# Filler matrix products on the tensor engine in the layer prologues and the attention loop, plus a re-indexed key-load wait

A Trainium2 kernel in raw Bass, reviewed for correctness before it was run.

## The reference

~~~python
import math
import jax, jax.numpy as jnp
from jax import lax
import numpy as np
D_MODEL = 1024
BATCH = 1
SEQ = 1024
DEPTH = 2
DEC_BATCH = 1
DEC_SEQ = 32
PAST_LEN = 128
CHUNK = 64
N_META = 16
HEAD_DIM = 64
N_HEADS = 8
N_KV_HEADS = 2
N_GROUPS = N_HEADS // N_KV_HEADS
IDX_HEADS = 4
IDX_DIM = 64
ROT_DIM = HEAD_DIM // 4
ROPE_THETA = 500000.0
CONV_DIM = D_MODEL // 2
CONV_WIDTH = 3
D_FF = 4 * D_MODEL
TOPK_MAX = 256
Q_BLOCK = 128
EPS = 1e-6
Q_COLS = N_HEADS * HEAD_DIM
KV_COLS = N_KV_HEADS * HEAD_DIM
END_Q = Q_COLS
END_K = END_Q + KV_COLS
END_V = END_K + KV_COLS
END_IQ = END_V + IDX_HEADS * IDX_DIM
END_IK = END_IQ + IDX_DIM
END_IW = END_IK + IDX_HEADS
END_CB = END_IW + CONV_DIM
END_CC = END_CB + CONV_DIM
END_CX = END_CC + CONV_DIM
END_GA = END_CX + D_MODEL
D_IN = END_GA + D_MODEL
kernel_name = "hybrid_dsa_shortconv_stream_step"
def rms_norm(x, g):
    xf = x.astype(jnp.float32)
    y = xf * lax.rsqrt(jnp.mean(xf * xf, axis=-1, keepdims=True) + EPS)
    return (y * g.astype(jnp.float32)).astype(x.dtype)
def rope(x, pos):
    half = ROT_DIM // 2
    inv = jnp.exp(-math.log(ROPE_THETA) * jnp.arange(half, dtype=jnp.float32) * (2.0 / ROT_DIM))
    ang = pos.astype(jnp.float32)[:, None] * inv[None, :]
    cos = jnp.cos(ang)[None, :, None, :]
    sin = jnp.sin(ang)[None, :, None, :]
    xr = x[..., :ROT_DIM].astype(jnp.float32)
    x1, x2 = xr[..., :half], xr[..., half:]
    rot = jnp.concatenate([x1 * cos - x2 * sin, x2 * cos + x1 * sin], axis=-1).astype(x.dtype)
    return jnp.concatenate([rot, x[..., ROT_DIM:]], axis=-1)
def dsa_attend(q, qi, wi, q_chunk, k, v, ki, key_chunk, topk):
    f32 = jnp.float32
    s = jnp.einsum('bqhd,bld->bqhl', qi.astype(f32), ki.astype(f32)) * (IDX_DIM ** -0.5)
    score = jnp.einsum('bqh,bqhl->bql', wi.astype(f32), jax.nn.relu(s))
    adm = key_chunk[None, :] <= q_chunk[:, None]
    score = jnp.where(adm[None], score, -jnp.inf)
    _, idx = lax.top_k(score, topk)
    valid = key_chunk[idx] <= q_chunk[None, :, None]
    kg = jax.vmap(lambda kb, ib: kb[ib])(k, idx)
    vg = jax.vmap(lambda vb, ib: vb[ib])(v, idx)
    logits = jnp.einsum('bqhgd,bqkhd->bqhgk', q.astype(f32), kg.astype(f32)) * (HEAD_DIM ** -0.5)
    logits = jnp.where(valid[:, :, None, None, :], logits, -jnp.inf)
    p = jax.nn.softmax(logits, axis=-1)
    o = jnp.einsum('bqhgk,bqkhd->bqhgd', p, vg.astype(f32))
    return o.astype(q.dtype)
def sparse_attention(q, qi, wi, q_chunk, k, v, ki, key_chunk, topk):
    B, L = q.shape[0], q.shape[1]
    if L <= Q_BLOCK:
        return dsa_attend(q, qi, wi, q_chunk, k, v, ki, key_chunk, topk)
    nb = -(-L // Q_BLOCK)
    pad = nb * Q_BLOCK - L
    def blocks(a):
        a = jnp.pad(a, [(0, 0), (0, pad)] + [(0, 0)] * (a.ndim - 2))
        a = a.reshape((B, nb, Q_BLOCK) + a.shape[2:])
        return jnp.moveaxis(a, 1, 0)
    qc = jnp.pad(q_chunk, (0, pad), mode='edge').reshape(nb, Q_BLOCK)
    out = lax.map(lambda xs: dsa_attend(xs[0], xs[1], xs[2], xs[3], k, v, ki, key_chunk, topk),
                  (blocks(q), blocks(qi), blocks(wi), qc))
    out = jnp.moveaxis(out, 0, 1).reshape((B, nb * Q_BLOCK) + out.shape[3:])
    return out[:, :L]
def token_mixers(h, pos, q_chunk, key_chunk, k_past, v_past, ki_past, conv_past,
                 w_in, conv_w, w_attn_out, w_conv_out, w_o, topk):
    B, L, _ = h.shape
    z = h @ w_in
    q, k, v, qi, ki, wi, cb, cc, cx, ga, gb = jnp.split(
        z, [END_Q, END_K, END_V, END_IQ, END_IK, END_IW, END_CB, END_CC, END_CX, END_GA], axis=-1)
    q = rope(q.reshape(B, L, N_HEADS, HEAD_DIM), pos).reshape(B, L, N_KV_HEADS, N_GROUPS, HEAD_DIM)
    k_new = rope(k.reshape(B, L, N_KV_HEADS, HEAD_DIM), pos)
    v_new = v.reshape(B, L, N_KV_HEADS, HEAD_DIM)
    qi = rope(qi.reshape(B, L, IDX_HEADS, IDX_DIM), pos)
    ki_new = rope(ki[:, :, None, :], pos)[:, :, 0, :]
    wi = wi * (IDX_HEADS ** -0.5)
    k_all = jnp.concatenate([k_past, k_new], axis=1)
    v_all = jnp.concatenate([v_past, v_new], axis=1)
    ki_all = jnp.concatenate([ki_past, ki_new], axis=1)
    o = sparse_attention(q, qi, wi, q_chunk, k_all, v_all, ki_all, key_chunk, topk)
    y_a = o.reshape(B, L, Q_COLS) @ w_attn_out
    u = cc * cx
    u_pad = jnp.concatenate([conv_past, u], axis=1)
    conv = sum(conv_w[j] * u_pad[:, j:j + L] for j in range(CONV_WIDTH))
    y_b = (cb * conv) @ w_conv_out
    conv_new = u_pad[:, -(CONV_WIDTH - 1):]
    m = jax.nn.sigmoid(ga) * y_a + jax.nn.sigmoid(gb) * y_b
    return m @ w_o, k_new, v_new, ki_new, conv_new
def trunk_layer(x, pos, q_chunk, key_chunk, k_past, v_past, ki_past, conv_past, gains,
                w_in, conv_w, w_attn_out, w_conv_out, w_o, w_up, w_down, topk):
    a, k_new, v_new, ki_new, conv_new = token_mixers(
        rms_norm(x, gains[0]), pos, q_chunk, key_chunk, k_past, v_past, ki_past, conv_past,
        w_in, conv_w, w_attn_out, w_conv_out, w_o, topk)
    x = x + rms_norm(a, gains[1])
    f = jnp.square(jax.nn.relu(rms_norm(x, gains[2]) @ w_up)) @ w_down
    x = x + rms_norm(f, gains[3])
    return x, k_new, v_new, ki_new, conv_new
def setup_inputs(seed: int = 0) -> dict:
    key = jax.random.key(seed)
    ks = jax.random.split(key, 16)
    f32 = jnp.float32
    def nrm(k, shape, scale):
        return jax.random.normal(k, shape, f32) * scale
    return {
        "x_prompt": nrm(ks[0], (BATCH, SEQ, D_MODEL), 1.0),
        "x_sample": nrm(ks[1], (DEC_BATCH, DEC_SEQ, D_MODEL), 1.0),
        "cache_k": nrm(ks[2], (DEPTH, DEC_BATCH, PAST_LEN, N_KV_HEADS, HEAD_DIM), 1.0),
        "cache_v": nrm(ks[3], (DEPTH, DEC_BATCH, PAST_LEN, N_KV_HEADS, HEAD_DIM), 1.0),
        "cache_kidx": nrm(ks[4], (DEPTH, DEC_BATCH, PAST_LEN, IDX_DIM), 1.0),
        "state_conv": nrm(ks[5], (DEPTH, DEC_BATCH, CONV_WIDTH - 1, CONV_DIM), 1.0),
        "meta_tokens": nrm(ks[6], (N_META, D_MODEL), 1.0),
        "norm_gains": 1.0 + nrm(ks[7], (DEPTH, 4, D_MODEL), 0.05),
        "w_in": nrm(ks[8], (DEPTH, D_MODEL, D_IN), D_MODEL ** -0.5),
        "conv_w": nrm(ks[9], (DEPTH, CONV_WIDTH, CONV_DIM), CONV_WIDTH ** -0.5),
        "w_attn_out": nrm(ks[10], (DEPTH, Q_COLS, D_MODEL), Q_COLS ** -0.5),
        "w_conv_out": nrm(ks[11], (DEPTH, CONV_DIM, D_MODEL), CONV_DIM ** -0.5),
        "w_o": nrm(ks[12], (DEPTH, D_MODEL, D_MODEL), D_MODEL ** -0.5),
        "w_up": nrm(ks[13], (DEPTH, D_MODEL, D_FF), D_MODEL ** -0.5),
        "w_down": nrm(ks[14], (DEPTH, D_FF, D_MODEL), D_FF ** -0.5),
    }
def reference(x_prompt, x_sample, cache_k, cache_v, cache_kidx, state_conv, meta_tokens,
              norm_gains, w_in, conv_w, w_attn_out, w_conv_out, w_o, w_up, w_down):
    B = x_prompt.shape[0]
    xp = jnp.concatenate(
        [jnp.broadcast_to(meta_tokens[None].astype(x_prompt.dtype), (B, N_META, D_MODEL)), x_prompt], axis=1)
    T = xp.shape[1]
    pos_p = jnp.arange(T, dtype=jnp.int32)
    chunk_p = jnp.where(pos_p < N_META, -1, (pos_p - N_META) // CHUNK)
    topk_p = min(TOPK_MAX, x_prompt.shape[1] // 4)
    k_empty = jnp.zeros((B, 0, N_KV_HEADS, HEAD_DIM), xp.dtype)
    ki_empty = jnp.zeros((B, 0, IDX_DIM), xp.dtype)
    conv_zero = jnp.zeros((B, CONV_WIDTH - 1, CONV_DIM), xp.dtype)
    xs = x_sample
    S = xs.shape[1]
    P = cache_k.shape[2]
    pos_s = P + jnp.arange(S, dtype=jnp.int32)
    qchunk_s = jnp.ones((S,), jnp.int32)
    kchunk_s = jnp.concatenate([jnp.zeros((P,), jnp.int32), jnp.ones((S,), jnp.int32)])
    topk_s = min(TOPK_MAX, (P + S) // 4)
    kp, vp, kip, cp = [], [], [], []
    ksl, vsl, kisl, csl = [], [], [], []
    for l in range(DEPTH):
        xp, k_n, v_n, ki_n, c_n = trunk_layer(
            xp, pos_p, chunk_p, chunk_p, k_empty, k_empty, ki_empty, conv_zero, norm_gains[l],
            w_in[l], conv_w[l], w_attn_out[l], w_conv_out[l], w_o[l], w_up[l], w_down[l], topk_p)
        kp.append(k_n); vp.append(v_n); kip.append(ki_n); cp.append(c_n)
        xs, k_n, v_n, ki_n, c_n = trunk_layer(
            xs, pos_s, qchunk_s, kchunk_s, cache_k[l], cache_v[l], cache_kidx[l], state_conv[l], norm_gains[l],
            w_in[l], conv_w[l], w_attn_out[l], w_conv_out[l], w_o[l], w_up[l], w_down[l], topk_s)
        ksl.append(k_n); vsl.append(v_n); kisl.append(ki_n); csl.append(c_n)
    y_prompt = xp[:, N_META:]
    y_sample = xs
    return (y_prompt, y_sample,
            jnp.stack(kp), jnp.stack(vp), jnp.stack(kip), jnp.stack(cp),
            jnp.stack(ksl), jnp.stack(vsl), jnp.stack(kisl), jnp.stack(csl))
_drawn_inputs = setup_inputs
def setup_inputs(seed=0):
    import zlib
    import numpy as np
    out = dict(_drawn_inputs(seed))
    spreads = {}
    factors = {}
    for name, (base, spread) in spreads.items():
        noise = np.random.default_rng([zlib.crc32(name.encode()), seed]).standard_normal(out[name].shape)
        drawn = base * np.exp(spread * noise) if base else spread * noise
        out[name] = __import__('jax').numpy.asarray(drawn.astype(out[name].dtype))
    for name, factor in factors.items():
        out[name] = (out[name] * factor).astype(out[name].dtype)
    return out
~~~

## The kernel before

This version passed the check below.

Parts that the change does not touch are left out, as marked.

~~~python
import numpy as np
import concourse.bass as bass
from concourse import mybir
from contextlib import ExitStack
F32, F32R, U32, BF16 = mybir.dt.float32, mybir.dt.float32r, mybir.dt.uint32, mybir.dt.bfloat16
I32 = mybir.dt.int32
ALU, ACT, AX = mybir.AluOpType, mybir.ActivationFunctionType, mybir.AxisListType
P = 128
D_MODEL, SEQ, DEPTH, DEC_SEQ, PAST = 1024, 1024, 2, 32, 128
CHUNK, N_META, HD, NH, NKV, NIDX, ROT = 64, 16, 64, 8, 2, 4, 16
CONV, D_FF, TOPK_P, TOPK_S, EPS = 512, 4096, 256, 40, 1e-6
GROUP = NH // NKV
KT = D_MODEL // P
META0, NEW0 = SEQ, SEQ + N_META
NTOK = SEQ + N_META + DEC_SEQ
T, NCH = 1074, 3
CW = T // NCH
PAST0, NKEY = NTOK, NTOK + PAST
SPECIAL = SEQ // P
MS = N_META + DEC_SEQ
ORDER = [SPECIAL] + list(range(SPECIAL))
ROWS = [P] * SPECIAL + [MS]
C_IK, C_K, C_V, C_IW = 768, 832, 960, 1088
QC, QG = 1092, 364
NROT = 15
NBLK = 18
NGATE, NCONV, NMERGE, NWO, NFB = 16, 12, 8, 8, 4
S_CONV, S_GATE = 0, NCONV
S_MERGE = S_GATE + NGATE
S_WO = S_MERGE + NMERGE
S_MLP = S_WO + NWO
NSLAB = S_MLP + NFB * 16
NRAW = KT + NSLAB
NDONE = NSLAB - NWO - KT
D_MLP = S_WO
EXT = [N_META + P * (i + 1) for i in range(SPECIAL)] + [MS + PAST]
RANKED = [SPECIAL] + list(range(1, SPECIAL))
SC_OFF, MB_OFF = {}, {}
# ... lines 39 to 42 left out
SC_COLS = _o
# ... lines 44 to 47 left out
MB_COLS = _o
BIG = 1e30
BITS = 31
SEARCHED = [(c, t) for c, t in enumerate(RANKED) if t not in (SPECIAL, 1)]
# ... lines 52 to 66 left out
NGRP = 9 * NKV
ROW_UNITS = [(i, g) for i in range(NGRP) for g in range(0 if EXT[ORDER[i // NKV]] <= 1024 else -1, GROUP)]
ROW_NO = {u: k for k, u in enumerate(ROW_UNITS)}
NROW = len(ROW_UNITS)
LONG = max(EXT)
PIECE = P - 8
PARTS = (0, PIECE - 1, CW - PIECE)
ITEMS = [(0, c) for c in range(NCH)] + [(j, c) for c in range(NCH) for j in range(1, KT)]
LAST = [NCH + (KT - 1) * (c + 1) - 1 for c in range(NCH)]
EVENTS = [(0, 0), (0, 1), (1, 0), (0, 2), (1, 1), (1, 2)]
SIDES = [2, 0, 1]
DOWNS = [(0, i) for i in range(NCH)] + [(j, i) for i in range(NCH) for j in range(1, KT)]
S_DOWN = S_MLP + NFB * 16 - KT
# ... lines 80 to 85 left out
CONV_STEPS = {0: (0, 0), 1: (0, 1), 4: (1, 0), 5: (1, 1), 7: (2, 0), 8: (2, 1), 11: (3, 0), 12: (3, 1)}
CONV_LOWS = {3: 0, 6: 1, 10: 2, 14: 3}
KEY_PARTS = [(META0, NTOK + PAST), (0, 2 * P), (2 * P, META0)]
# ... lines 89 to 93 left out
CONST_COLS = {"gain": DEPTH * 4 * KT, "convw": DEPTH * 3 * 4, "state": DEPTH * 4 * 2,
              "rcos": 9 * ROT, "rsin": 9 * ROT, "negk": 8, "posk": 8, "adm": EXT[SPECIAL], "ident": P}
def build(nc, d):
    ctx = ExitStack()
    with ctx:
        names = set()
        def sem(name):
            assert name not in names
            names.add(name)
            return ctx.enter_context(nc.semaphore(name))
# ... lines 104 to 118 left out
        ROW = (T * 4 + 31) // 32 * 32
# ... lines 120 to 124 left out
        X = at("X", [P, KT, T], F32, r_x)
        SC = at("SC", [P, SC_COLS], F32, r_x)
        MB = at("MB", [P, MB_COLS], BF16, r_x + SC_COLS * 4)
        r_e = r_x + SC_COLS * 4 + MB_COLS * 2 + 32
        EQ = at("EQ", [P, QC], F32, r_e)
        assert SC_COLS * 4 + MB_COLS * 2 + 32 + QC * 4 <= KT * T * 4 + 160
        GA = at("GA", [P, 2, T], F32, r_x)
        GB = at("GB", [P, 2, T], F32, r_x + 2 * ROW)
        MA = at("MA", [P, T], F32, r_x + 4 * ROW)
        MBB = at("MBB", [P, T], F32, r_x + 5 * ROW)
        MM = at("MM", [P, 2, T], F32, r_x + 6 * ROW)
# ... lines 136 to 161 left out
        AREA = [area(0, r_a, r_h), area(1, r_h, r_a)]
        PB = at("PB", [P, GROUP, LONG], F32, r_x)
# ... lines 164 to 166 left out
        V = at("V", [P, 10, NKV * HD], F32, r_q)
        IK = at("IK", [P, 2, NKEY], F32R, r_q + 10 * 256 * 4)
        SQ = at("SQ", [P, 2, T], F32, r_q)
        SS = at("SS", [P, T], F32, r_q + 2 * ROW)
        RS = at("RS", [P, T], F32, r_q + 3 * ROW)
        W = at("W", [P, 2, 2, KT, P], F32R, r_w)
        ST = at("ST", [P, NBLK, P], F32R, r_w)
        SB = at("SB", [P, QC], F32, r_w + NBLK * P * 4)
        RX = at("RX", [P, 3, QC], F32, r_w)
        assert 3 * QC * 4 <= NBLK * P * 4 + 4384
        R0 = at("R0", [P, EXT[7]], F32, r_e)
        KH = at("KH", [P, 4, P], F32R, r_w + NBLK * P * 4 + 4384)
# ... lines 179 to 181 left out
        QH = at("QH", [P, NH, P], F32R, r_m + 4160)
        PR = at("PR", [P, 3, PAST], F32, r_q + 4 * NKV * HD * 4)
        assert 4160 + 4096 <= MB_COLS * 2 and 3 * PAST <= 4 * NKV * HD
        PASS = at("PASS", [P, SC_COLS], BF16, r_q + 10 * 256 * 4)
        assert SC_COLS * 2 <= 2 * NKEY * 4
        RANK = at("RANK", [P, EXT[7]], F32, r_q + 10 * 256 * 4)
        PT = at("PT", [P, 3, 512], F32, r_q + 10 * 256 * 4)
        r_f = r_q + 10 * NKV * HD * 4
        SQE = at("SQE", [P, 2, CW], F32, r_f)
        DND = at("DND", [P, 3, PIECE], F32, r_f + 2880)
# ... lines 192 to 194 left out
        RAW = own("RAW", [P, 2, QC], F32)
        IQ = own("IQ", [P, 4, P], F32R)
        RT = own("RT", [P, 2, NROT, ROT], F32)
        WI = own("WI", [P, 2, NIDX], F32)
        CST = own("CST", [P, sum(CONST_COLS.values())], F32)
        cst, _c = {}, 0
        for k, n in CONST_COLS.items():
            cst[k] = CST[:, _c:_c + n]
            _c += n
        SQRT = own("SQRT", [P, 1], F32)
        identr = own("identr", [P, P], F32R)
        ones = own("ones", [P, P], F32)
        MEANC = own("MEANC", [P, 3, 6], F32)
        TU = own("TU", [P, 8], U32)
        TX = own("TX", [P, 8], U32)
        TC = own("TC", [P, 8], U32)
        CNT = own("CNT", [P, 8], F32)
        NEED = own("NEED", [P, 8], F32)
        LEAST = own("LEAST", [P, 3 * GROUP], F32)
        TAIL = own("TAIL", [P, GROUP], F32)
        DEN = own("DEN", [P, 3 * GROUP], F32)
        RDEN = own("RDEN", [P, 3 * GROUP], F32)
        CO = own("CO", [P, 4, 4], F32)
        TOP = own("TOP", [P, 8], F32)
        KTH = own("KTH", [P, 2], F32)
        PS = ctx.enter_context(nc.psum_tensor("PS", [P, 8, 512], F32))
        def bank(b, n=3):
            return PS[:, b:b + n, 0:CW]
        def ch(ap):
            return ap.rearrange("p (c n) -> p c n", c=NCH)
        flat = PS[:, :, :].rearrange("p b n -> p (b n)")
        inputs_in = sem("inputs_in")
        x_in = [sem("x_in%d" % i) for i in range(NCH)]
# ... lines 228 to 255 left out
        conv_tap = sem("conv_tap")
        qs_in, ks_in = [sem("qs_in0"), sem("qs_in1"), sem("qs_in2")], [sem("ks_in%d" % i) for i in range(len(KEY_PARTS))]
        logit_done, masked, tail_masked = sem("logit_done"), sem("masked"), sem("tail_masked")
        exp_done, rden_made, p_ready = sem("exp_done"), sem("rden_made"), sem("p_ready")
# ... lines 260 to 279 left out
        N_TOP = {SPECIAL: TOPK_S // 8 * 2, 1: (EXT[1] - TOPK_P) // 8 * 2 + 3}
        N_TOPK = 8 + sum(N_TOP.values()) + 8 * 7 + 1 + len(SEARCHED) * (BITS + 1) + 4 + 2 * BITS
        half_h = sem("half_h")
        STEPS = [(a, kv, kt) for a in range(9) for kv in range(NKV) for kt in range(len(key_tiles(ORDER[a])))]
        NU = len(STEPS)
        ENDS = [u + 1 for u, (_, _, kt) in enumerate(STEPS) if u + 1 == NU or STEPS[u + 1][2] == 0]
# ... lines 286 to 324 left out
        def _(g_):
            g_.memset(ones[:], 1.0).then_inc(ones_made, 1)
            g_.wait_ge(ones_made, 1)
            g_.sem_inc(raw_split, 2)
            def split(hi, lo, raw, count):
                one = ones[:, 0:1].broadcast_to(list(raw.shape))
                g_.tensor_tensor(hi, raw, one, ALU.mult).then_inc(hi_split, 1)
                g_.wait_ge(hi_split, count)
                g_.tensor_tensor(lo, raw, hi.bitcast(F32), ALU.subtract).then_inc(raw_split, 1)
            def wq_lo(l, k):
                WQ = AREA[l][0]
# ... lines 336 to 338 left out
            def edge_add(l, i, j):
                n = (l * NCH + i) * KT + j
                g_.wait_ge(sqe_made, n + 1)
                if j == 0:
                    g_.wait_ge(sumc_done, edge_no(l, 0, i))
                    g_.tensor_tensor(S0[:, :], SQE[:, 0, :], ones[:, 0:1].broadcast_to([P, CW]), ALU.mult)\
                      .then_inc(sqe_added, 1)
                else:
# ... lines 347 to 350 left out
            for l in range(DEPTH):
# ... lines 352 to 392 left out
                for c in range(NCH):
                    for j in range(KT):
# ... lines 395 to 397 left out
                        if j == 0:
                            g_.wait_ge(sumc_done, mid_no(l, EVENTS.index((0, c))) + 1)
                            g_.tensor_tensor(ss, SQD[:, 0, :], ones[:, 0:1].broadcast_to([P, CW]), ALU.mult)\
                              .then_inc(sqd_added, 1)
                        else:
# ... lines 403 to 416 left out
                if l + 1 < DEPTH:
# ... lines 418 to 420 left out
                    for k in range(1, KT):
                        wq_lo(l + 1, k)
                        for j in range(3 * k - 3, min(3 * k, KT)):
                            edge_add(l + 1, 1, j)
        @block.tensor
        def _(pe):
            def slab(l, i, s, b0, act, ks=range(KT), signal=True):
                ks = list(ks)
                for k in ks:
                    last = slab_step(s, b0, act, k, k == ks[0], k == ks[-1])
                last.then_inc(slab_done if signal else half_done, 1)
            def slab_step(s, b0, act, k, first, last):
                for w, a in ((0, 0), (0, 1), (1, 0)):
                    for c in range(NCH):
                        mm = nc.tensor.matmul(PS[:, b0 + c, 0:CW], W[:, s, w, k, :],
                                              act[:, a, k, c * CW:(c + 1) * CW],
                                              start=(first and w == 0 and a == 0), stop=(last and w == 1))
                return mm
            def item(w, bank_, j, c, act, ks, first, last):
                for k in ks:
                    for h, a in ((0, 0), (0, 1), (1, 0)):
                        mm = nc.tensor.matmul(PS[:, bank_, 0:CW], w[:, h, k, :], act[:, a, k, c * CW:(c + 1) * CW],
                                              start=(k == first and h == 0 and a == 0), stop=(k == last and h == 1))
                return mm
            def chunk_sums(l, e):
# ... lines 446 to 451 left out
                for i, o in enumerate(PARTS):
                    last = nc.tensor.matmul(PS[0:PIECE, 6, e * 3 + i:e * 3 + i + 1],
                                            SS[:, c * CW + o:c * CW + o + PIECE], ones[:, 0:1],
                                            start=True, stop=True)
                last.then_inc(sumc_done, 1)
            def chunk_broadcast(l, e):
# ... lines 458 to 460 left out
                for i, o in enumerate(PARTS):
                    last = nc.tensor.matmul(PS[:, 7, o:o + PIECE], ones[0:PIECE, :], DNC[0:PIECE, e % 2, i, :],
                                            start=True, stop=True)
                last.then_inc(rsc_bcast, 1)
            def first_slabs(act, ready, drained):
# ... lines 466 to 475 left out
                return 7 if w == 3 or i == 2 else 6
            def edge_sums(l, w, i):
                q, b = edge_no(l, w, i), edge_bank(w, i)
                if w == 3:
                    pe.wait_ge(dsq_added, (l - 1) * len(DOWNS) + (i + 1) * KT)
                    if l > 1 or i:
                        pe.wait_ge(x_edge, ((l - 1) * NCH + i) * KT)
                else:
                    pe.wait_ge(sqe_added, (l * NCH + i + 1) * KT)
                    if i:
                        pe.wait_ge(hn_made, (l * NCH + i) * KT)
                if q:
                    pe.wait_ge(meanc_made, q)
                src_ = S3[i % 2] if w == 3 else S0
                for p, o in enumerate(PARTS):
                    last = nc.tensor.matmul(PS[0:PIECE, b, p:p + 1], src_[:, o:o + PIECE], ones[:, 0:1],
                                            start=True, stop=True)
                last.then_inc(sumc_done, 1)
            def edge_broadcast(l, w, i):
                pe.wait_ge(dnc_made, edge_no(l, w, i) + 1)
                for p, o in enumerate(PARTS):
                    last = nc.tensor.matmul(PS[:, edge_bank(w, i), o:o + PIECE], ones[0:PIECE, :], DND[0:PIECE, p, :],
                                            start=True, stop=True)
                last.then_inc(rsc_bcast, 1)
            pe.wait_ge(consts_ready, 2)
            pe.wait_ge(ones_made, 1)
            for l in range(DEPTH):
                (WQ, A, ALO, CU, CY, CB, CC, GS, WR, SQC, SQD, DNC, H, HN, KS, QS, PA, O2, WD, WE) = AREA[l]
                def proj(n, ks=range(KT)):
                    if n >= 9:
                        return
                    t = ORDER[n]
                    m = ROWS[t]
                    if n and 0 in ks:
                        pe.wait_ge(sb_copied, l * 9 + n)
                    for k in ks:
                        if n == 0:
                            pe.wait_ge(hq_hi, l * NCH * KT + k + 1)
                            pe.wait_ge(hq_lo, l * NCH * KT + k + 1)
                            pe.wait_ge(raw_split, l * NRAW + k + 3)
                        if k == 0 and n in (1, 3):
                            pe.wait_ge(hq_hi, (l * NCH + (n + 3) // 2) * KT)
                            pe.wait_ge(hq_lo, (l * NCH + (n + 3) // 2) * KT)
                        for a, w in ((0, 0), (0, 1), (1, 0)):
                            for b in range(3):
                                last = nc.tensor.matmul(PS[0:m, b, 0:QG], H[:, a, k, t * P:t * P + m],
                                                        WQ[:, k, w, b * QG:(b + 1) * QG],
                                                        start=(k == 0 and w == 0 and a == 0),
                                                        stop=(k == KT - 1 and a == 1))
                    if KT - 1 in ks:
                        last.then_inc(proj_done, 1)
                def turn(n, blocks, b0, evacs):
                    m = ROWS[ORDER[n]]
                    if evacs:
                        pe.wait_ge(turned_out, l * 36 + evacs)
                    for i, blk in enumerate(blocks):
                        o = (b0 + i // 4) * 512 + (i % 4) * P
                        last = nc.tensor.matmul(flat[:, o:o + m], ST[0:m, blk, :], identr[0:m, 0:m],
                                                start=True, stop=True)
                    last.then_inc(turned, 1)
                def scores(n, h):
                    t = ORDER[n]
                    m = ROWS[t]
                    if t not in RANKED:
                        return
                    j = RANKED.index(t)
                    if h == 0:
                        pe.wait_ge(turned_out, l * 36 + 4 * n + 2)
                    if 4 * j + h:
                        pe.wait_ge(idx_relu, l * 32 + 4 * j + h)
                    for dst, key, w in pieces(t):
                        for x in range(2):
                            last = nc.tensor.matmul(flat[0:m, 2560 + dst:2560 + dst + w],
                                                    IQ[:, h, 0:m], IK[:, x, key:key + w],
                                                    start=(x == 0), stop=(x == 1))
                    last.then_inc(idx_done, 1)
                if l == 0:
                    edge_sums(0, 0, 0)
                    edge_broadcast(0, 0, 0)
                    proj(0, range(0, 4))
                    edge_sums(0, 0, 1)
                    proj(0, range(4, 6))
                    edge_broadcast(0, 0, 1)
                    proj(0, range(6, 8))
                else:
                    pe.wait_ge(ditem_drained, l * len(DOWNS))
                    proj(0, range(0, 2))
                    edge_sums(l, 3, 2)
                    edge_broadcast(l, 0, 1)
                    proj(0, range(2, 4))
                    edge_broadcast(l, 3, 2)
                    proj(0, range(4, 8))
                proj(1, range(0, 4))
                edge_sums(l, 0, 2)
                proj(1, range(4, 6))
                edge_broadcast(l, 0, 2)
                proj(1, range(6, 8))
                pe.wait_ge(past_lo, (l + 1) * 2)
                def early(i, k0, k1):
                    if k0 == 0:
                        slab_in(l, S_CONV + i)
                        if i == 0:
                            pe.wait_ge(sb_copied, (l + 1) * 9)
                        else:
                            pe.wait_ge(cc_drained, l * 4 + 1)
                    for k in range(k0, k1):
                        for w, a in ((0, 0), (0, 1), (1, 0)):
                            for c in range(NCH):
                                last = nc.tensor.matmul(bank(conv_bank(i) + c, 1)[:, 0, :], WE[i][:, w, k, :],
                                                        H[:, a, k, c * CW:(c + 1) * CW],
                                                        start=(k == 0 and w == 0 and a == 0),
                                                        stop=(k == KT - 1 and w == 1))
                    if k1 == KT:
                        last.then_inc(slab_done, 1)
                for n in range(9):
                    pe.wait_ge(st_hi, (l * 9 + n + 1) * 3)
                    pe.wait_ge(st_lo, (l * 9 + n + 1) * 3)
                    turn(n, [8, 9, 10, 11, 12, 13], 3, 4 * n)
                    proj(n + 2, range(0, 2))
                    turn(n, range(8), 3, 4 * n + 2)
                    scores(n, 0)
                    proj(n + 2, range(2, 4))
                    if n >= 7:
                        early(0, 6 * (n - 7), 6 * (n - 7) + 1)
                    turn(n, range(14, 18), 3, 4 * n + 3)
                    scores(n, 1)
                    proj(n + 2, range(4, 6))
                    if n == 7:
                        early(0, 1, 3)
                    if n == 8:
                        early(0, 7, 8)
                    scores(n, 2)
                    proj(n + 2, range(6, 8))
                    if n == 7:
                        early(0, 3, 4)
# ... lines 611 to 625 left out
                    slab(l, i, i % 2, conv_bank(i), H)
                with pe.Fori(0, NGATE // 2 - 1) as g:
                    for s in range(2):
                        slab_in(l, S_GATE + g * 2 + s)
                        pe.wait_ge(conv_drained, l * 8 + 7 + s)
                        pe.wait_ge(gates_drained, l * NGATE + g * 2 + s + 1)
                        slab(l, g, s, 3 - 3 * s, H)
                for s in range(2):
                    slab_in(l, S_GATE + NGATE - 2 + s)
                    pe.wait_ge(gates_drained, (l + 1) * NGATE - 1 + s)
                    for k in range(KT):
                        last = slab_step(s, 3 - 3 * s, H, k, k == 0, k == KT - 1)
                        if s and k in (4, 5):
                            last.then_inc(half_h, 1)
                    last.then_inc(slab_done, 1)
                pe.wait_ge(gates_drained, (l + 1) * NGATE + 2)
                pe.wait_ge(v_put, (l + 1) * 9)
                pe.wait_ge(past_in, (l + 1) * 32)
                def logits(i, g):
                    a, kv = divmod(i, NKV)
                    t = ORDER[a]
                    m, k = ROWS[t], ROW_NO[i, g]
                    if kv == 0 and (i, g - 1) not in ROW_NO:
                        if a != 2 and a < 4:
                            pe.wait_ge(ks_in[a * 2 // 3], (l + 1) * 16)
                        pe.wait_ge(qs_in[a % 3], (l * 3 + a // 3 + 1) * 16)
                    if k >= 2:
                        before, q = ROW_UNITS[k - 2]
                        if q < 0:
                            pe.wait_ge(tail_masked, (l * NKV + before % NKV + 1) * GROUP)
                        else:
                            pe.wait_ge(masked, (l * NGRP + before) * GROUP + q + 1)
                    c0 = 1024 * (k % 2)
                    if g < 0:
                        units = [(q, N_META * q, META0, N_META) for q in range(GROUP)]
                    else:
                        units = [(g, dst, key, w) for dst, key, w in row_pieces(t)]
                    for q, dst, key, w in units:
                        for x in range(2):
                            last = nc.tensor.matmul(flat[0:m, c0 + dst:c0 + dst + w],
                                                    QS[:, a % 3, GROUP * kv + q, 0:m],
                                                    KS[:, 2 * kv + x, key:key + w],
                                                    start=(x == 0), stop=(x == 1))
                    last.then_inc(logit_done, 1)
                def turn_p(u):
                    a, kv, kt = STEPS[u]
                    t, i = ORDER[a], NKV * a + kv
                    m = ROWS[t]
                    dst, _, w, _ = key_tiles(t)[kt]
                    if u >= 2:
                        pe.wait_ge(pt_made, l * NU + u - 1)
                    for g in range(GROUP):
                        if kt == 0:
                            pe.wait_ge(p_ready, (l * NGRP + i) * GROUP + g + 1)
                        last = nc.tensor.transpose(PS[0:w, 4 + u % 2, g * m:(g + 1) * m],
                                                   prob(PA, i, g)[0:m, dst:dst + w], cst["ident"][0:m, 0:m])
                    last.then_inc(turned_p, 1)
                def values(u):
                    a, kv, kt = STEPS[u]
                    t = ORDER[a]
                    m = ROWS[t]
                    _, _, w, vt = key_tiles(t)[kt]
                    pe.wait_ge(pt_made, l * NU + u + 1)
                    if kt == 0 and a > 0:
                        pe.wait_ge(o_made, (l * NGRP + NKV * (a - 1) + kv + 1) * 2)
                    nc.tensor.matmul(PS[:, 6 + kv, 0:GROUP * m], V[0:w, vt, :],
                                            PT[0:w, u % 3, 0:GROUP * m],
                                     start=(kt == 0), stop=(kt == len(key_tiles(t)) - 1))\
                        .then_inc(pv_done, 1)
                for i, g in ROW_UNITS:
                    if i < 2:
                        logits(i, g)
                turn_p(0)
                for u, (a, kv, kt) in enumerate(STEPS):
                    i, n = NKV * a + kv, len(key_tiles(ORDER[a]))
                    for j, g in ROW_UNITS:
                        if j == i + 2 and min(max(g, 0), n - 1) == kt:
                            logits(j, g)
                    if u + 1 < NU:
# ... lines 705 to 845 left out
        def _(act):
# ... lines 847 to 856 left out
            def edge_root(l, w, i):
                mean_root(edge_no(l, w, i), PS[0:PIECE, 7 if w == 3 or i == 2 else 6, 0:3])
            def edge_squares(l, i, js):
                for j in js:
# ... lines 861 to 870 left out
            def h_rows(l, i, js):
                H, HN = AREA[l][12:14]
# ... lines 873 to 894 left out
            act.wait_ge(inputs_in, 16)
            copy(identr[:], cst["ident"][:]).then_inc(consts_ready, 1)
            for s_ in (gates_drained, up_drained):
                act.sem_inc(s_, 2)
            for s_ in (gates_stored[0], gates_stored[1], conv_out):
                act.sem_inc(s_, 16)
            nc.scalar.activation(SQRT[:, :], cst["ident"][:, 0:1], ACT.Sqrt)
            edge_squares(0, 0, range(KT))
            wq_high(0, range(1))
# ... lines 904 to 916 left out
            for l in range(DEPTH):
# ... lines 918 to 929 left out
                def copy_out(n):
# ... lines 931 to 934 left out
                    if n:
# ... lines 936 to 938 left out
                        act.wait_ge(v_put, nn)
                    copy(SB[0:m, :].rearrange("p (b c) -> p b c", b=3), PS[0:m, 0:3, 0:QG])\
                        .then_inc(sb_copied, 1)
                def put_v(n):
# ... lines 943 to 970 left out
                def cc_copy(j):
                    act.wait_ge(slab_done, l * NDONE + S_CONV + 3 * j + 1)
                    if j:
                        act.wait_ge(conv_drained, l * 8 + 2 * j - 1)
                    copy(ch(CC[:, :]), bank(conv_bank(3 * j))).then_inc(cc_drained, 1)
                copy_out(0)
                act.wait_ge(past_lo, (l + 1) * 2)
# ... lines 978 to 985 left out
                for n, t in enumerate(ORDER):
# ... lines 987 to 991 left out
                    if n:
                        act.wait_ge(qs_stored, nn * 16)
                        act.wait_ge(ks_stored, nn * 16)
                    copy(IQ[:, :, 0:m], PS[:, 3, :].rearrange("p (h n) -> p h n", h=4)[:, :, 0:m])\
                        .then_inc(turned_out, 1)
                    copy(IK[:, :, t * P:t * P + m],
                         PS[:, 4, 0:2 * P].rearrange("p (h n) -> p h n", h=2)[:, :, 0:m])\
                        .then_inc(turned_out, 1)
                    put_v(n + 1)
# ... lines 1001 to 1007 left out
                    if n == 0:
                        act.wait_ge(past_stored, (l + 1) * 16)
                    copy(KH[:, :, 0:m], PS[:, 3, :].rearrange("p (h n) -> p h n", h=4)[:, :, 0:m])\
                        .then_inc(turned_out, 1)
                    act.wait_ge(turned_out, l * 36 + 4 * n + 4)
# ... lines 1013 to 1028 left out
                def gate(g, s, rows):
                    act.wait_ge(slab_done, l * NDONE + S_GATE + g * 2 + s + 1)
                    act.wait_ge(gates_stored[s], (l * 8 + g + 1) * 16)
                    nc.scalar.activation(ch(GS[:, s, :]), bank(3 - 3 * s), ACT.Sigmoid)\
                        .then_inc(gates_drained, 1)
                    act.wait_ge(gates_drained, l * NGATE + g * 2 + s + 3)
# ... lines 1035 to 1039 left out
                def k_load(i):
                    cols = slice(KEY_PARTS[i][0], KEY_PARTS[i][1])
                    act.dma_start(KS[:, :, cols].bitcast(F32), d["ks_keep"][:, :, cols]).then_inc(ks_in[i], 16)
                with act.Fori(0, NGATE // 2 - 1) as g:
                    for s in range(2):
# ... lines 1045 to 1070 left out
                i = 0
                for u, (a, kv, kt) in enumerate(STEPS):
                    t, now = ORDER[a], NKV * a + kv
                    m, w, n = ROWS[t], key_tiles(t)[kt][2], len(key_tiles(t))
                    if kv == 0 and kt == 0 and 0 < a < 7:
                        q_load(a + 2)
                    act.wait_ge(turned_p, l * NU + u + 1)
                    if u >= 3:
                        act.wait_ge(pv_done, l * NU + u - 2)
                    copy(PT[0:w, u % 3, 0:GROUP * m], PS[0:w, 4 + u % 2, 0:GROUP * m]).then_inc(pt_made, 1)
                    for g in range(GROUP):
                        if now + 1 < NGRP and min(g, n - 1) == kt:
                            exponent(now + 1, g)
                    if i + 1 < len(ENDS) and u == ENDS[i + 1] + 1:
# ... lines 1085 to 1106 left out
                with act.Fori(0, NMERGE // 2 - 1) as g:
                    for s in range(2):
                        merge_tile(g, s, True)
                for s in range(2):
                    n = l * NMERGE + NMERGE - 2 + s
                    act.wait_ge(merge_step, n + 1)
                    copy(H[:, 0, NMERGE - 2 + s, :], MM[:, s, :]).then_inc(m_hi, 1)
                def wo_item(n):
                    j, c = ITEMS[n]
                    act.wait_ge(item_done, l * len(ITEMS) + n + 1)
                    if l or n >= 3:
                        act.wait_ge(sqc_added, l * len(ITEMS) + n - 2)
                    nc.scalar.activation(SQC[:, n % 3, :], PS[:, n % 6, 0:CW], ACT.Square).then_inc(sqc_made, 1)
                    copy(X[:, j, c * CW:(c + 1) * CW], PS[:, n % 6, 0:CW]).then_inc(item_drained, 1)
                def kept(ap, c):
                    return ap[:, :, c * CW:(c + 1) * CW]
                def mid_load(c):
                    act.dma_start(kept(HN, c), kept(d["x_keep"] if l else d["xT"], c)).then_inc(xt_mid, 16)
                def std_c(e):
                    mean_root(mid_no(l, e), PS[0:PIECE, 6, e * 3:e * 3 + 3])
                def rs_c(e):
                    c = EVENTS[e][1]
                    act.wait_ge(rsc_bcast, mid_no(l, e) + 1)
                    copy(RS[:, c * CW:(c + 1) * CW], PS[:, 7, 0:CW]).then_inc(rsc_copied, 1)
                def h2_rows(c, js):
                    for j in js:
# ... lines 1133 to 1135 left out
                        nc.scalar.activation(H[:, 0, j, cols], X[:, j, cols], ACT.Copy,
                                             scale=cst["gain"][:, l * 32 + 16 + j:l * 32 + 17 + j]).then_inc(h2_hi, 1)
                        if i >= 2:
                            act.wait_ge(sqd_added, i - 1)
# ... lines 1140 to 1142 left out
                act.wait_ge(m_lo, (l + 1) * NMERGE)
                nc.scalar.activation(SQRT[:, :], cst["ident"][:, 0:1], ACT.Sqrt)
                if l:
                    act.wait_ge(edge_stored, l * NCH * 16)
# ... lines 1147 to 1173 left out
                def relu(i, s):
                    nc.scalar.activation(ch(SQ[:, s, :]), bank(3 * s), ACT.Relu).then_inc(up_drained, 1)
                def a_hi_row(i, jj, s):
                    act.wait_ge(up_sq, l * 32 + i + 1)
# ... lines 1178 to 1196 left out
                with act.Fori(1, NFB) as b:
                    up_evacuations(b, 0)
                nc.scalar.activation(SQRT[:, :], cst["ident"][:, 0:1], ACT.Sqrt)
                act.wait_ge(mid_stored, (l + 1) * NCH * 16)
                def down_square(m):
# ... lines 1202 to 1204 left out
                    if m >= 2:
                        act.wait_ge(dsq_added, l * len(DOWNS) + m - 1)
                    nc.scalar.activation(PS[:, 4 + m % 2, 0:CW], X[:, j, side(i)], ACT.Square).then_inc(dsq_made, 1)
                def edge_load(i):
                    act.dma_start(ALO[:, :, side(i)], d["x_keep"][:, :, side(i)]).then_inc(xt_edge, 16)
# ... lines 1210 to 1253 left out
        def _(dve):
            V_ = nc.vector
            def newton(q, dn):
# ... lines 1257 to 1267 left out
                if q:
                    dve.wait_ge(rsc_bcast, q)
                V_.tensor_tensor(dn, cst["ident"][0:PIECE, 0:PIECE].unsqueeze(1).broadcast_to([PIECE, 3, PIECE]),
                                 r.unsqueeze(2).broadcast_to([PIECE, 3, PIECE]), ALU.mult).then_inc(dnc_made, 1)
            def edge_newton(l, w, i):
# ... lines 1273 to 1283 left out
            def edge_rows(l, i, js, add=False):
                ALO = AREA[l - 1][2]
                dve.wait_ge(rsc_bcast, edge_no(l, 3, i) + 1)
                dve.wait_ge(xt_edge, ((l - 1) * NCH + i + 1) * 16)
                for j in js:
                    x, n = X[:, j, side(i)], ((l - 1) * NCH + i) * KT + j
                    V_.scalar_tensor_tensor(x, x, cst["gain"][:, l * 32 - 8 + j:l * 32 - 7 + j], PS[:, 7, 0:CW],
                                            ALU.mult, ALU.mult).then_inc(edge_scaled, 1)
                    if add and j > 1:
# ... lines 1293 to 1298 left out
            def hn_rows(l, i, js):
                H, HN = AREA[l][12:14]
# ... lines 1301 to 1305 left out
                for j in js:
                    V_.scalar_tensor_tensor(HN[:, j, side(i)], X[:, j, side(i)], cst["gain"][:, l * 32 + j:l * 32 + j + 1],
                                            PS[:, 7 if i == 2 else 6, 0:CW], ALU.mult, ALU.mult).then_inc(hn_made, 1)
                    if j > 1:
                        lo(j - 2)
# ... lines 1311 to 1331 left out
            def mid_rows(l, c, js):
# ... lines 1333 to 1336 left out
                def lo(j):
                    dve.wait_ge(h2_hi, i + j + 1)
                    V_.scalar_tensor_tensor(H[:, 1, j, cols], X[:, j, cols],
                                            cst["gain"][:, l * 32 + 16 + j:l * 32 + 17 + j],
                                            H[:, 0, j, cols].bitcast(F32), ALU.mult, ALU.subtract).then_inc(h2_lo, 1)
                for j in js:
                    V_.scalar_tensor_tensor(X[:, j, cols], X[:, j, cols],
                                            cst["gain"][:, l * 32 + 8 + j:l * 32 + 9 + j],
                                            RS[:, cols], ALU.mult, ALU.mult).then_inc(mid_scaled, 1)
                    if j > 1:
# ... lines 1347 to 1365 left out
            for l in range(DEPTH):
# ... lines 1367 to 1696 left out
                def down(b, j, s, first=False):
                    row_ = X[:, bass.ds(j, 1), :].rearrange("p a (c n) -> p (a c) n", c=NCH)
                    dve.wait_ge(slab_done, l * NDONE + D_MLP + b * 16 + 8 + j + 1)
                    if first:
                        V_.tensor_copy(row_, bank(3 * s)).then_inc(down_drained, 1)
                    else:
                        V_.tensor_tensor(row_, row_, bank(3 * s), ALU.add).then_inc(down_drained, 1)
                up(0)
                with dve.Fori(0, 4) as g:
# ... lines 1706 to 1713 left out
                def down_add(n):
                    j, i = DOWNS[n]
                    x = X[:, j, side(i)]
                    dve.wait_ge(ditem_done, l * len(DOWNS) + n + 1)
                    V_.tensor_tensor(x, x, PS[:, n % 4, 0:CW], ALU.add).then_inc(ditem_drained, 1)
                def square_add(m):
                    i, j = divmod(m, KT)
# ... lines 1721 to 1809 left out
OUTS = {"yT": (P, KT, T), "kvi": (DEPTH, NTOK, C_IW - C_IK), "conv_o": (DEPTH, P, 4, 4)}
def program(nc, arrays):
    d = {k: nc.dram_tensor("in_" + k, v.shape, F32, kind="ExternalInput").ap() for k, v in arrays.items()}
    for k, shape in OUTS.items():
        d[k] = nc.dram_tensor("out_" + k, shape, F32, kind="ExternalOutput").ap()
    d["x_keep"] = nc.dram_tensor("x_keep", (P, KT, T), F32, kind="Internal").ap()
    d["qs_keep"] = nc.dram_tensor("qs_keep", (9, P, NH, P), F32, kind="Internal").ap()
    d["ks_keep"] = nc.dram_tensor("ks_keep", (P, 4, NKEY), F32, kind="Internal").ap()
    d["gates"] = nc.dram_tensor("gates", (NGATE, P, T), F32, kind="Internal").ap()
# ... lines 1819 to 1835 left out
~~~

## The change

The change keeps the tensor engine busy where it would wait, so that its clock stays at full rate when the real products arrive. A helper, `idle_products`, multiplies `ones` by the identity into a PSUM bank that is free at that point and whose result nobody needs. Runs of these products are placed around the first norm and first projection of each layer, and before the first probability transposes of the early attention blocks. The wait on the key parts is also re-indexed so that each early block waits for the part it first reads.

~~~diff
--- before.py
+++ after.py
@@ -496,8 +496,11 @@
                 for p, o in enumerate(PARTS):
                     last = nc.tensor.matmul(PS[:, edge_bank(w, i), o:o + PIECE], ones[0:PIECE, :], DND[0:PIECE, p, :],
                                             start=True, stop=True)
                 last.then_inc(rsc_bcast, 1)
+            def idle_products(bank, n):
+                for _ in range(n):
+                    nc.tensor.matmul(PS[:, bank, 0:P], ones[:, :], cst["ident"], start=True, stop=True)
             pe.wait_ge(consts_ready, 2)
             pe.wait_ge(ones_made, 1)
             for l in range(DEPTH):
                 (WQ, A, ALO, CU, CY, CB, CC, GS, WR, SQC, SQD, DNC, H, HN, KS, QS, PA, O2, WD, WE) = AREA[l]
@@ -549,23 +552,31 @@
                                                     IQ[:, h, 0:m], IK[:, x, key:key + w],
                                                     start=(x == 0), stop=(x == 1))
                     last.then_inc(idx_done, 1)
                 if l == 0:
+                    idle_products(5, 28)
                     edge_sums(0, 0, 0)
+                    idle_products(5, 9)
                     edge_broadcast(0, 0, 0)
+                    idle_products(5, 18)
                     proj(0, range(0, 4))
+                    idle_products(5, 26)
                     edge_sums(0, 0, 1)
                     proj(0, range(4, 6))
                     edge_broadcast(0, 0, 1)
                     proj(0, range(6, 8))
                 else:
                     pe.wait_ge(ditem_drained, l * len(DOWNS))
+                    idle_products(5, 12)
                     proj(0, range(0, 2))
                     edge_sums(l, 3, 2)
                     edge_broadcast(l, 0, 1)
                     proj(0, range(2, 4))
                     edge_broadcast(l, 3, 2)
-                    proj(0, range(4, 8))
+                    proj(0, range(4, 7))
+                    idle_products(5, 12)
+                    proj(0, range(7, 8))
+                    idle_products(5, 34)
                 proj(1, range(0, 4))
                 edge_sums(l, 0, 2)
                 proj(1, range(4, 6))
                 edge_broadcast(l, 0, 2)
@@ -646,9 +657,9 @@
                     t = ORDER[a]
                     m, k = ROWS[t], ROW_NO[i, g]
                     if kv == 0 and (i, g - 1) not in ROW_NO:
                         if a != 2 and a < 4:
-                            pe.wait_ge(ks_in[a * 2 // 3], (l + 1) * 16)
+                            pe.wait_ge(ks_in[(a + 1) // 2], (l + 1) * 16)
                         pe.wait_ge(qs_in[a % 3], (l * 3 + a // 3 + 1) * 16)
                     if k >= 2:
                         before, q = ROW_UNITS[k - 2]
                         if q < 0:
@@ -673,8 +684,10 @@
                     m = ROWS[t]
                     dst, _, w, _ = key_tiles(t)[kt]
                     if u >= 2:
                         pe.wait_ge(pt_made, l * NU + u - 1)
+                    if kt == 0 and a < 5:
+                        idle_products(4 + u % 2, 3)
                     for g in range(GROUP):
                         if kt == 0:
                             pe.wait_ge(p_ready, (l * NGRP + i) * GROUP + g + 1)
                         last = nc.tensor.transpose(PS[0:w, 4 + u % 2, g * m:(g + 1) * m],
~~~

## The check

The check is the build for the chip, then a run in the instruction-level simulator with its race detector on. The run must end, and the outputs must be finite and agree with the reference within bounds. The ways it can end:

A. it passes
B. a data race: two accesses to the same memory (SBUF, PSUM or DRAM) that nothing orders, a PSUM bank conflict among them
C. a semaphore race: a wait that different increments can meet, or an increment or clear that is not ordered with a wait and can change what the wait sees
D. deadlock or hang: instructions wait on each other for ever, whether the build finds the cycle, the simulator stops, or the run times out
E. NaN or inf turns up in an output or on the way
F. wrong values: finite, but they differ from the reference by more than the check allows
G. a read of memory that was never written or still holds another tile's data, or an access out of bounds
H. the build refuses the kernel: no space, an operand or instruction that the hardware rules do not allow, or a check of the builder such as low-precision accumulation
I. the chip stops the program with an error

## The review, before the run

Filler products look harmless because nobody reads them. They still write columns 0 to 127 of a bank on all partitions, so each call needs a bank that no other engine is using.

**Operands.** `ones` and `cst["ident"]` are F32 [128, 128]. PE waits `consts_ready` 2 and `ones_made` 1 before the layer loop. Both are ready, and the shapes and dtypes are legal.

**Layer 0, bank 5.** The edge sums and broadcasts use banks 6 and 7, and `proj` uses 0 to 2. `turn` uses 3 and 4. The first `scores` at `flat[2560...]` is bank 5, later on PE itself and with `start=True`. Nothing else visible touches bank 5 this early. Safe.

**Attention, bank 4 + u % 2.** For u >= 2 the new call follows `pe.wait_ge(pt_made, l * NU + u - 1)`, so the copy of step u-2 has left that bank. For u = 0 and 1, the earlier wait `gates_drained, (l + 1) * NGATE + 2` covers the gate tiles in banks 3 to 5. Logits use 0 to 3 and values use 6 and 7. The real transposes follow in PE order. Safe.

**Key waits.** For a = 0, 1, 3, `(a + 1) // 2` gives 0, 1, 2. Block a = 1 reads token columns 0 to 127, in `KEY_PARTS[1]`. The old index gave 0, 0, 2, so the new one is stricter where it matters. Each part receives 16 per layer, matching `(l + 1) * 16`. Safe.

**Split projection.** `range(4, 7)` then `range(7, 8)` covers the same k. `start` needs k == 0 and `proj_done` fires once, at KT-1. The fillers between use bank 5 and leave the accumulation in banks 0 to 2 alone.

**Layer 1 prologue, bank 5: least trust.** PE runs:

`pe.wait_ge(ditem_drained, l * len(DOWNS))`
`idle_products(5, 12)`

For l = 1 the wait is 24. It says that DVE has taken the last down product out of banks 0 to 3, which is what `proj` needs. It says nothing about bank 5 beyond what DVE had done or waited for before that add.

ScalarE uses banks 4 and 5 as scratch for the squares of the finished rows: `nc.scalar.activation(PS[:, 4 + m % 2, 0:CW], X[:, j, side(i)], ACT.Square).then_inc(dsq_made, 1)`. The last is m = 23, so its bank is 4 + 1 = 5. Its row is (j, i) = (7, 2), and `DOWNS[23]` is that same row. Square 23 therefore needs the very add that brings `ditem_drained` to 24, and that add also releases PE.

ScalarE then writes bank 5, columns 0 to 357, and DVE's `square_add(23)` consumes it. Meanwhile PE writes columns 0 to 127 of the same bank twelve times.

The semaphore that would close this is `dsq_added`. `edge_sums(l, 3, 2)` does wait for `(l - 1) * 24 + 24`, but it stands after the fillers and after `proj(0, range(0, 2))`. The two later layer-1 calls, 12 and 34 products, come after it and are safe. Earlier edge sums of w = 3 ask only for 8 and 16.

One indirect route remains. `edge_sums(1, 0, 1)` presumably ran at the end of layer 0 and waits on `sqe_added` and `hn_made`. It would order bank 5 only if ScalarE and DVE had put square 23 and its addition before those signals. That code is left out, but placing projection work ahead of the `dsq_added` wait suggests those squares are still in flight.

The Trainium skill's PSUM page says that two engines on one bank and quadrant at once are a collision, writes included. If a filler lands between the square and its addition, the sum of squares is also wrong, but the race detector should report first. Bank 3 is not used by `proj`, and its down products are drained by then, so it was the free bank at this point.

No semaphore is added, and no wait count grows beyond its supply, so a hang is unlikely.

A 0.17, B 0.74, C 0.01, D 0.02, E 0.01, F 0.03, G 0.01, H 0.01, I 0.00.

Forecast: B

## The result

The version failed with a data race.

~~~text
PsumBankConflict: PSUM bank conflict (core 0): PE WRITE(PS) and the earlier Activation WRITE(PS) both use PSUM bank 5, partitions 0-31, and nothing orders them: the earlier instruction is Activation instruction #720 and engine PE is only synchronized with Activation instructions through #718. Two engines may not access one 2048-byte PSUM bank within the same 32-partition quadrant at the same time, reads included and whether or not their bytes overlap (here partitions 0-127 on Activation and 0-127 on PE): the bank is one single-ported RAM per partition and the hardware does not arbitrate. On trn2 the NEFF runs to completion and NRT reports TRAINIUM_NC_ERROR_TYPE_PSUM_COLLISION (NRT_EXEC_COMPLETED_WITH_ERR, code 1004), a colliding read can return corrupted data and a colliding Activation or DVE write is mostly dropped; measured for every pairing of a PE write, an Activation read or write and a DVE read or write in one block, clean across quadrants and across banks. Order the two with a semaphore wait, or put them on different banks. (neuron-cc's scheduler fences such pairs, in a pass concourse does not run; Tile serializes the accesses to each PSUM bank.)
Prior Instruction I-16545 : ACT Activation wait:S[dsq_added]>=22 out=[dt.float32@PS_set+2560:[[4096, 128], [1, 358]]] in=[dt.float32@X_49_set+7876:[[8592, 128], [1, 358]], 0, 1, 0] func=ActivationFunctionType.Square  update:S[dsq_made]++1
Current Instruction I-7893 :  PE Matmult wait:S[ditem_drained]>=24 out=[dt.float32@PS_set+2560:[[4096, 128], [1, 128]]] in=[dt.float32@CST_127_set+584:[[712, 128], [1, 128]], dt.float32@ones_130_set:[[128, 128], [1, 128]]] start_tensor_calc=True stop_tensor_calc=True tile_size=(128, 128) tile_position=(0, 0) 
~~~

## The repair

A later version passed the same check. Against the failing version:

~~~diff
--- before.py
+++ after.py
@@ -560,28 +560,28 @@
                     idle_products(5, 18)
                     proj(0, range(0, 4))
                     idle_products(5, 26)
                     edge_sums(0, 0, 1)
                     proj(0, range(4, 6))
                     edge_broadcast(0, 0, 1)
                     proj(0, range(6, 8))
                 else:
                     pe.wait_ge(ditem_drained, l * len(DOWNS))
-                    idle_products(5, 12)
+                    idle_products(3, 12)
                     proj(0, range(0, 2))
                     edge_sums(l, 3, 2)
                     edge_broadcast(l, 0, 1)
                     proj(0, range(2, 4))
                     edge_broadcast(l, 3, 2)
                     proj(0, range(4, 7))
-                    idle_products(5, 12)
+                    idle_products(3, 12)
                     proj(0, range(7, 8))
-                    idle_products(5, 34)
+                    idle_products(3, 34)
                 proj(1, range(0, 4))
                 edge_sums(l, 0, 2)
                 proj(1, range(4, 6))
                 edge_broadcast(l, 0, 2)
                 proj(1, range(6, 8))
                 pe.wait_ge(past_lo, (l + 1) * 2)
                 def early(i, k0, k1):
                     if k0 == 0:
                         slab_in(l, S_CONV + i)
~~~

## Which parts matter

Each of these was run through the same check:

- only the part of the repair at lines 569 to 569 (from `idle_products(5, 12)`) of the failing version: passed the check
- only the part of the repair at lines 576 to 578 (from `idle_products(5, 12)`) of the failing version: failed with a data race, as before

## Why

**The fault.** The first filler call of the second layer writes PSUM bank 5 while ScalarE's last square of the first layer may still be using it. In the `else` branch PE runs:

`pe.wait_ge(ditem_drained, l * len(DOWNS))`
`idle_products(5, 12)`

`DOWNS` has 3 + 3·7 = 24 entries, so at l = 1 the wait asks for 24. This is the wait on the tool's current instruction, `wait:S[ditem_drained]>=24`. Its operands are `ones` and the identity, and its output starts at 2560 = 5·512, which is bank 5. What the wait directly proves is that DVE has taken all 24 down products out of banks 0 to 3 (`PS[:, n % 4, 0:CW]`).

The prior instruction is a `Square` with `wait:S[dsq_added]>=22`. The code waits for `l * len(DOWNS) + m - 1`, so l = 0 and m = 23. The output bank is `4 + m % 2` = 5. The input offset agrees: 7876 = 7·1074 + 358, which is row 7 at chunk 1, and `SIDES[2]` is 1. So this is row (7, 2), which is also `DOWNS[23]`.

One event thus frees both engines. The add that brings `ditem_drained` to 24 finishes the row that ScalarE squares last, and it also satisfies the wait that stands in front of PE's fillers. Nothing then orders PE's write against square 23 or its addition. The tool says PE is synchronized with Activation only through #718, and this square is #720.

The semaphore that covers it is `dsq_added`. PE waits for it at 24 in `edge_sums(l, 3, 2)`, but that call stands after the first twelve fillers and `proj(0, range(0, 2))`.

**The repair.** Line 569 alone, `idle_products(3, 12)`, passed the check. The other part alone, lines 576 to 578, failed with the same race. So line 569 is the cure.

It is a real cure and does not merely silence the check. Bank 3 held down products n = 3, 7, …, 23. The existing `ditem_drained` wait proves all of them drained. `proj` uses banks 0 to 2, and the next visible user of bank 3 is `turn`, on PE itself with `start=True`.

Lines 576 and 578 have nothing to do with the fault. Those fillers come after the wait for 24 on `dsq_added`, so bank 5 is free by then. The layer 0 fillers, the attention fillers and the `ks_in` index stayed unchanged in the run that passed.

**What is not settled.** The tool's report names one pair, so it does not say whether DVE's read in `square_add` would also have been reported. Which instruction #718 is cannot be counted out. Placing a wait for 24 on `dsq_added` before the fillers in bank 5 should also order the pair; this was not run.

## On a chip

It can do harm on a chip. The Trainium skill's page "PSUM — Partial Sum Buffer" gives a TensorE write and a ScalarE write that overlap in time in one bank and quadrant as a measured collision: the run ends with status 1004 and the ScalarE write is mostly dropped, so squares would be lost from the norm's sum. From the code alone, a filler that lands between the square and its addition would also replace columns 0 to 127 of the squares without any overlap in time.

## The review in hindsight

The forecast was right, and the place was the one the tool named. The deciding step was to ask what `ditem_drained` proves: "It says nothing about bank 5." The review then counted the last square as m = 23, bank 5, row (7, 2), and saw that the same add releases both PE and ScalarE. The tool's `dsq_added>=22` and input offset 7876 confirm that count.

It left one route open, that `edge_sums(1, 0, 1)` might order the pair through `sqe_added` and `hn_made`. The code for that was left out, and the tool's "only synchronized with Activation instructions through #718" closes it.

Its reading of the later layer-1 calls as safe was borne out, since line 569 alone passed. It also named bank 3 as the free bank, which the repair chose.

## What to carry to other kernels

A matrix product whose result nobody reads is still a PSUM write, and its bank needs the same proof of ownership as any other. When such work is put after an existing wait, list which banks that wait proves free, choose among those, and check which engine uses the chosen bank next and what orders that use after the filler work. A semaphore that drains one group of banks need not cover scratch that another engine keeps in a neighbouring bank. Check especially the last trip of the earlier loop, where one event can release both engines at once.
